# A change to a kernel

A Trainium2 kernel in raw Bass. Each change is traced through the code before it is run; then its result is given, and at the end why.

## The inputs

From the reference program:

~~~python
D_MODEL = 1024
BATCH = 1
SEQ = 256
DEPTH = 1
N_MEM = 256
ATTN_HEADS = 8
HEAD_DIM = 64
D_ATTN = ATTN_HEADS * HEAD_DIM
D_CONV = D_MODEL - D_ATTN
CONV_WIDTH = 31
Q_BLOCK = 128
MEM_HEADS = 4
MEM_HEAD_DIM = D_MODEL // MEM_HEADS
N_GROUPS = 4
EXPERTS_PER_GROUP = 8
N_EXPERTS = N_GROUPS * EXPERTS_PER_GROUP
TOP_K_IN_GROUP = 2
D_EXPERT = D_MODEL // 2
EPS = 1e-6
OFF_Q = 0
OFF_K = OFF_Q + D_ATTN
OFF_V = OFF_K + D_ATTN
OFF_F = OFF_V + D_ATTN
OFF_C = OFF_F + ATTN_HEADS
D_IN = OFF_C + 2 * D_CONV
HG_HEADS = 8
HG_DK = 128
HG_DV = 128
HG_WIDTH = HG_HEADS * HG_DK
HG_VWIDTH = HG_HEADS * HG_DV
HG_CHUNK = 64
NSA_HEADS = 16
NSA_KV = 4
NSA_GROUP = NSA_HEADS // NSA_KV
NSA_DH = 64
NSA_WIDTH = NSA_HEADS * NSA_DH
NSA_KVW = NSA_KV * NSA_DH
CMP_LEN = 32
CMP_STRIDE = 16
CMP_HIDDEN = 256
SEL_BLOCK = 64
SEL_TOPK = 16
WINDOW = 512
Q_BLOCK_2 = 64
ROPE_THETA = 500000.0
ROPE_DIM = NSA_DH // 4
D_FF = 4 * D_MODEL
PLE_DIM = 256
NEG = -1e30
N_IN = int(sum(IN_SIZES))
def setup_inputs(seed=0):
    out = dict(first_inputs(seed))
    for name, value in second_inputs(seed + 1).items():
        if name != "x":
            out[name + "_2"] = value
    return out
def setup_inputs(seed=0):
    import zlib
    import numpy as np
    out = dict(_drawn_inputs(seed))
    spreads = {}
    factors = {'b_dw': 2.804,
     'conv_ln_b': 3.82,
     'norm_mem_g': 4.055,
     'mem_norm_g': 4.771,
     'b_route_group': 21.56,
     'b_route_expert': 36.922,
     'cmp_pe_k_2': 8.0,
     'b_glu': 2.862,
     'norm_ffn_g': 8.0}
    for name, (base, spread) in spreads.items():
        noise = np.random.default_rng([zlib.crc32(name.encode()), seed]).standard_normal(out[name].shape)
        drawn = base * np.exp(spread * noise) if base else spread * noise
        out[name] = jnp.asarray(drawn.astype(out[name].dtype))
    for name, factor in factors.items():
        out[name] = (out[name] * factor).astype(out[name].dtype)
    return out
~~~

## The kernel

This version passes the check below. Parts that the changes do not touch are left out, as marked.

~~~python
from contextlib import ExitStack
import numpy as np
# ... lines 3 to 8 stand in the diff
ACT = mybir.ActivationFunctionType
AX = mybir.AxisListType
P = 128
T, D = 256, 1024
TT, KT = T // P, D // P
EPS = 1e-6
BIG = 1e30
HEADS, HEAD_DIM = 8, 64
# ... lines 17 to 32 left out
ROPE_DIM, ROPE_THETA = 16, 500000.0
# ... lines 34 to 36 left out
PAGE = 2048
# ... lines 38 to 44 left out
def shape_constants():
    cols, parts = {}, []
    def put(name, a):
        a = np.asarray(a, np.float32).reshape(P, -1)
        start = sum(x.shape[1] for x in parts)
        cols[name] = (start, start + a.shape[1])
        parts.append(a)
# ... lines 52 to 61 left out
    half = ROPE_DIM // 2
    inv = (ROPE_THETA ** (-np.arange(half) * 2.0 / ROPE_DIM)).astype(np.float32)
# ... lines 64 to 66 left out
    put("sin", to_half(np.sin(angle)))
    end = np.arange(N_CMP) * CMP_STRIDE + CMP_LEN - 1
    seen = to_half((end[None, :] <= np.arange(T)[:, None]).astype(np.float32))
    put("cmp_seen", seen)
    put("cmp_bias", (seen - 1.0) * np.float32(BIG))
    return np.concatenate(parts, 1), cols
def two_blocks_kernel(nc, d, const_cols, out):
    ctx = ExitStack()
# ... lines 75 to 80 stand in the diff
        cols = sb("cols", [P, 256])
        small = sb("small", [P, 512])
        route_w = sb("route_w", [P, KT, 36])
        route_b = sb("route_b", [P, 36])
        forget_w = sb("forget_w", [P, KT, HEADS])
        forget_b = sb("forget_b", [HEADS, 1])
        pos = sb("pos", [P, TT, EXPERTS])
        gate = sb("gate", [P, TT, EXPERTS])
        busiest = sb("busiest", [P, 1], I32)
        ps = ctx.enter_context(nc.psum_tensor("ps", [P, BANKS, 512], F32))
        sems = {}
        def sem(name):
            if name not in sems:
                sems[name] = ctx.enter_context(nc.semaphore(name))
            return sems[name]
        for b in range(BANKS):
            sem(f"bank_filled{b}"), sem(f"bank_drained{b}")
        def page(i, start=0, size=PAGE):
            if i < 12:
# ... lines 100 to 105 stand in the diff
            a, b = const_cols[name]
            return consts[:, a:b]
        ident = const("ident")
        param_col, at = {}, 0
        for name, n in PARAM_ROWS:
            param_col[name] = at
            at += n
        n_rows = at
# ... lines 114 to 120 left out
        xT = grid(page(2), KT)
# ... lines 122 to 157 left out
        nkv = ring[:, 3 * SLOT + 2 * PAGE:3 * SLOT + 2 * PAGE + TT * 1536].rearrange("p (t n) -> p t n", t=TT)
# ... lines 159 to 169 left out
        cmp_wv2 = CMP[:, 1280:1408].rearrange("p (c n) -> p c n", c=2)
        cmp_hid = CMP[:, 1408:1664]
        cmp_hidT = CMP[:, 1664:1920].rearrange("p (c n) -> p c n", c=2)
        cmp_kT = CMP[:, 1920:1980]
        cmp_v = page(13, 1024, 1024).rearrange("p (g n) -> p g n", g=NSA_KV)
        ffT = [grid(page(3 + n), KT) for n in range(4)]
        mlp_out = grid(page(7), TT)
        p_tok = grid(page(8, 0, 512), TT)
# ... lines 178 to 183 stand in the diff
        units, unit_at = [], {}
        def unit(name, src, k, n, n_slots):
            slot = len(units) % n_slots if n_slots == 6 else (len(units) - first_late) % 3
            unit_at[name] = (len(units), slot, k, n)
            units.append((name, src, slot, k, n))
        off_c = 3 * D_ATTN + HEADS
        for name, start in (("conv_g", off_c + D_CONV), ("conv_a", off_c), ("q", 0), ("k", D_ATTN), ("v", 2 * D_ATTN)):
            unit(name, rows(d["w_in"][0], KT)[:, :, start:start + 512], KT, 512, 6)
# ... lines 192 to 208 left out
        for key, w in (("branch_b", "w_branch_b_2"), ("out2_", "w_out_2")):
            for c in range(2):
                unit(f"{key}{c}", rows(d[w][0], KT)[:, :, c * 512:c * 512 + 512], KT, 512, 3)
        for c in range(8):
            unit(f"up{c}", rows(d["w_up_2"][0], KT)[:, :, c * 512:c * 512 + 512], KT, 512, 3)
        for c in range(2):
            for k in range(4):
                unit(f"down{c}{k}", rows(d["w_down_2"][0][k * D:k * D + D], KT)[:, :, c * 512:c * 512 + 512], KT, 512, 3)
# ... lines 217 to 222 stand in the diff
                before_experts = list(loads)
                loads = [v + 16 * PAIRS for v in loads]
            loads[slot] += 16
            landed_value[name] = loads[slot]
        def slot_view(slot, k, n):
            return ring[:, slot * SLOT:slot * SLOT + k * n].rearrange("p (k n) -> p k n", k=k)
        expert_w = [slot_view(expert_slot[n], *((KT, 512) if n < 4 else (4, 1024))) for n in range(6)]
        fills, unit_last_fill = {}, {}
        def filled_by(eng, name):
            n = fills[name]
            eng.wait_ge(sem(f"bank_filled{n % BANKS}"), n // BANKS + 1)
            return ps[:, n % BANKS, :]
        def drained_by(eng, *names):
            for name in names:
                n = fills[name]
                eng.wait_ge(sem(f"bank_drained{n % BANKS}"), n // BANKS + 1)
# ... lines 239 to 245 left out
        for branch, (kT, v0) in enumerate(((ksT, 768), (kwT, 1280))):
            for t in range(TT):
                for half in range(2):
                    n = len(blocks2)
                    blocks2.append(dict(
                        name=f"nsa{branch}{t}{half}", t=t, nk=P * (t + 1), n=2 + n, scale=1.0, branch=branch, half=half,
                        p=page((6, 7, 10)[n % 3], 0, HEADS * P * (t + 1)).rearrange("p (h k) -> p h k", h=HEADS),
                        pt=page((8, 12)[n % 2], 0, HEADS * P * (t + 1)).rearrange("p (n q) -> p n q", q=P),
                        q=lambda h, t=t, half=half: nq_rotT[64 * (h % 2):64 * (h % 2) + 64, 4 * half + h // 2, t * P:t * P + P],
# ... lines 255 to 260 stand in the diff
            return [stat(64 + 24 * blk["n"] + 8 * j, 8) for j in range(3)]
        with nc.Block() as block:
            @block.tensor
            def _(pe):
                def open_bank(name):
                    n = fills[name] = len(fills)
                    if n >= BANKS:
                        pe.wait_ge(sem(f"bank_drained{n % BANKS}"), n // BANKS)
                    return ps[:, n % BANKS, :]
                def close_bank(ins, name):
                    ins.then_inc(sem(f"bank_filled{fills[name] % BANKS}"), 1)
                def use(name):
                    _, slot, k, n = unit_at[name]
                    pe.wait_ge(sem(f"weights_landed{slot}"), landed_value[name])
                    return slot_view(slot, k, n)
                def feature_major(name, tag, rhs):
                    w = use(name)
                    for c in range(2):
                        bank = open_bank(f"{tag}{c}")
                        for half in range(2):
                            at = (2 * c + half) * P
                            for k in range(KT):
                                mm = nc.tensor.matmul(bank[:, half * T:half * T + T], w[:, k, at:at + P], rhs[:, k, :],
                                                      start=k == 0, stop=k == KT - 1)
                        close_bank(mm, f"{tag}{c}")
                    unit_last_fill[name] = f"{tag}1"
                def token_major(name, tag, lhs):
                    w = use(name)
                    for t in range(TT):
                        bank = open_bank(f"{tag}{t}")
# ... lines 291 to 293 left out
                        close_bank(mm, f"{tag}{t}")
                    unit_last_fill[name] = f"{tag}1"
                def transposes(tag, src):
                    for j in range(4):
                        bank = open_bank(f"{tag}{j}")
                        for k in (2 * j, 2 * j + 1):
                            for t in range(TT):
                                at = (k % 2) * T + t * P
                                mm = nc.tensor.transpose(bank[:, at:at + P], src[:, t, k * P:k * P + P], ident)
                        close_bank(mm, f"{tag}{j}")
                def turn_half(tag, src, t):
                    for f in range(2):
                        bank = open_bank(f"{tag}{t}{f}")
# ... lines 307 to 309 left out
                        close_bank(mm, f"{tag}{t}{f}")
                def half_turned(tag, t):
                    drained_by(pe, f"{tag}{t}0", f"{tag}{t}1")
                def token_pair(names, lhs, before_part):
                    w = [use(name) for name in names]
                    for t in range(TT):
                        for c, name in enumerate(names):
                            if (t, c) in before_part:
                                before_part[t, c]()
                            bank = open_bank(f"{name}{t}")
                            for k in range(KT):
                                mm = nc.tensor.matmul(bank, lhs[:, k, t * P:t * P + P], w[c][:, k, :], start=k == 0, stop=k == KT - 1)
                            close_bank(mm, f"{name}{t}")
                    for name in names:
                        unit_last_fill[name] = f"{name}1"
                def feature_pair(names, rhs, turn_second, second_turned):
                    w = [use(names[0])]
                    banks = {}
                    for t in range(TT):
                        for u, name in enumerate(names):
                            if t == 0 and u == 1:
                                turn_second()
                                w.append(use(name))
                            if t == 1 and u == 0:
                                second_turned()
                            for c in range(2):
                                if t == 0:
                                    banks[u, c] = open_bank(f"{name}{c}")
                                for half in range(2):
                                    at, to = (2 * c + half) * P, half * T + t * P
                                    for k in range(KT):
                                        mm = nc.tensor.matmul(banks[u, c][:, to:to + P], w[u][:, k, at:at + P], rhs[:, k, t * P:t * P + P],
                                                              start=k == 0, stop=k == KT - 1)
                                if t == 1:
                                    close_bank(mm, f"{name}{c}")
                    for name in names:
                        unit_last_fill[name] = f"{name}1"
# ... lines 347 to 349 left out
                def scores(blk):
                    nk = blk["nk"]
                    per = 512 // nk
                    for f in range(HEADS // per):
                        name = f"{blk['name']}S{f}"
                        bank = open_bank(name)
# ... lines 356 to 362 left out
                        close_bank(mm, name)
                def turn_probs(blk):
                    pe.wait_ge(sem("probs_ready"), blk["n"] + 1)
                    tiles = HEADS * blk["nk"] // P
                    flat = blk["p"].rearrange("p h (j k) -> p (h j) k", k=P)
                    for f in range(tiles // 4):
                        name = f"{blk['name']}T{f}"
                        bank = open_bank(name)
                        for j in range(4):
                            mm = nc.tensor.transpose(bank[:, j * P:j * P + P], flat[:, 4 * f + j, :], ident)
                        close_bank(mm, name)
                def weigh_values(blk):
                    nj = blk["nk"] // P
                    drained_by(pe, *[f"{blk['name']}T{f}" for f in range(HEADS * nj // 4)])
                    bank = open_bank(f"{blk['name']}O")
                    for n, h in enumerate(HEAD_OF):
# ... lines 379 to 381 left out
                    close_bank(mm, f"{blk['name']}O")
                pe.wait_ge(sem("consts_landed"), 16)
                pe.wait_ge(sem("params_landed"), 16 * (len(PARAM_ROWS) + 1))
                bank = open_bank("params")
                nc.tensor.transpose(bank[:, 0:n_rows], page(8, 0, P)[0:n_rows, :], ident[0:n_rows, 0:n_rows])
                close_bank(nc.tensor.transpose(bank[:, P:P + 4 * TAPS], page(8, P, P)[0:4 * TAPS, :],
# ... lines 388 to 390 left out
                feature_pair(["conv_g", "conv_a"], xT, lambda: normed_half("mixT", 1, 2), lambda: half_turned("mixT", 1))
                feature_major("q", "q", xT)
                feature_major("k", "k", xT)
                pe.wait_ge(sem("forget_landed"), 32)
                bank = open_bank("forget")
                for k in range(KT):
                    mm = nc.tensor.matmul(bank[0:HEADS, 0:T], forget_w[:, k, :], xT[:, k, :], start=k == 0, stop=k == KT - 1)
                close_bank(mm, "forget")
                token_major("v", "v", xT)
                pe.wait_ge(sem("mem_normed"), 2)
                transposes("memT", mem_normed)
                drained_by(pe, *[f"memT{j}" for j in range(4)])
                for c in range(2):
                    feature_major(f"mem_kv{c}", f"mem_k{c}", memT)
                pe.wait_ge(sem("key_bias_ready"), 1)
                drained_by(pe, "q0", "q1", "k0", "k1", "v0", "v1")
# ... lines 407 to 430 left out
                drained_by(pe, "attn1T0", "attn1T1")
# ... lines 432 to 435 left out
                drained_by(pe, "mem_q00", "mem_q01", "mem_q10", "mem_q11")
# ... lines 437 to 453 left out
                drained_by(pe, "crossT00", "crossT01", "crossT10", "crossT11")
# ... lines 455 to 461 left out
                drained_by(pe, *[f"crossO{f}" for f in range(4)])
# ... lines 463 to 484 left out
                def experts(tag, n_pairs, landed_sems, landed_base):
                    s = lambda name: sem(f"{tag}_{name}")
# ... lines 487 to 496 left out
                    def product(n, first, tiles, name):
                        for e in range(2):
                            slot = expert_slot[first + e]
                            pe.wait_ge(landed_sems[slot], landed_base[slot] + (n + 1) * 16)
# ... lines 501 to 540 left out
                landed = [sem(f"weights_landed{b}") for b in range(6)]
# ... lines 542 to 553 left out
                for c in range(2):
                    token_major(f"hg{c}", f"hg{c}", xT)
                def level(n):
                    pe.wait_ge(sem("level_ready"), n + 1)
                    if n and LEVELS[n - 1] == P:
                        src = grid(hx[n % 2], HG_HEADS)
                        for f in range(2):
                            bank = open_bank(f"level{n}_{f}")
# ... lines 562 to 564 left out
                            close_bank(mm, f"level{n}_{f}")
                        return
                    left, right = (grid(hk, HG_HEADS), grid(hq, HG_HEADS)) if n == 0 else [grid(hx[n % 2], HG_HEADS)] * 2
                    for f in range(4):
                        bank = open_bank(f"level{n}_{f}")
# ... lines 570 to 573 left out
                        close_bank(mm, f"level{n}_{f}")
                late = ["nq0", "nq1", "kv0", "kv1", "kv2", "ga0", "ga1", "gb0", "gb1"]
                for n in range(len(LEVELS) + 1):
                    token_major(late[n], late[n], xT)
                    if n == 2:
                        pe.wait_ge(sem("gates_landed"), 16)
                        bank = open_bank("sel_gates")
                        for t in range(TT):
                            for k in range(KT):
                                mm = nc.tensor.matmul(bank[:, t * 48:t * 48 + 48], xT[:, k, t * P:t * P + P], w_gates[:, k, :],
                                                      start=k == 0, stop=k == KT - 1)
                        close_bank(mm, "sel_gates")
                    level(n)
                def both_halves(key, start):
                    for f in range(2):
                        bank = open_bank(f"{key}T{f}")
# ... lines 590 to 595 left out
                        close_bank(mm, f"{key}T{f}")
                drained_by(pe, *[f"{u}{t}" for u in ("nq0", "nq1", "kv0") for t in range(TT)])
# ... lines 598 to 604 left out
                drained_by(pe, *[f"level{len(LEVELS)}_{f}" for f in range(2)])
                drained_by(pe, *[f"hi{c}{t}" for c in range(2) for t in range(TT)])
                diag = scores_diag.rearrange("p (h t q) -> p h t q", h=HG_HEADS, t=TT)
                cross = grid(scores_cross, HG_HEADS)
                for t in range(TT):
                    for f in range(2):
                        bank = open_bank(f"rec{t}{f}")
# ... lines 612 to 617 left out
                        close_bank(mm, f"rec{t}{f}")
                drained_by(pe, "kcT0", "kcT1", "vcT0", "vcT1")
                w = [use("cmp_k"), use("cmp_v")]
                bank = open_bank("cmp_hid")
# ... lines 622 to 625 left out
                close_bank(mm, "cmp_hid")
                unit_last_fill["cmp_k"] = unit_last_fill["cmp_v"] = "cmp_hid"
                drained_by(pe, *[f"nq_rotT{j}" for j in range(4)], "ksT0", "ksT1", "kwT0", "kwT1")
                scores(blocks2[0])
                scores(blocks2[1])
                drained_by(pe, "cmp_hid")
                bank = open_bank("cmp_hidT")
                for c in range(2):
                    mm = nc.tensor.transpose(bank[:, c * P:c * P + P], cmp_hid[:, c * P:c * P + P], ident)
                close_bank(mm, "cmp_hidT")
                drained_by(pe, "cmp_hidT")
                pe.wait_ge(sem("cmp_w2_landed"), 48)
                bank = open_bank("cmp_kT")
# ... lines 639 to 641 left out
                close_bank(mm, "cmp_kT")
                bank = open_bank("cmp_v")
# ... lines 644 to 647 left out
                close_bank(mm, "cmp_v")
                pe.wait_ge(sem("y_a_ready"), 1)
                transposes("y_aT", normed)
                drained_by(pe, "cmp_kT", *[f"nqT{j}" for j in range(4)])
                for t in range(TT):
                    for odd in range(2):
                        bank = open_bank(f"cmpS{t}{odd}")
# ... lines 655 to 658 left out
                        close_bank(mm, f"cmpS{t}{odd}")
                drained_by(pe, *[f"y_aT{j}" for j in range(4)])
                token_major("branch_a0", "branch_a0", y_aT)
                for t in range(TT):
                    pe.wait_ge(sem("cmp_probs_ready"), t + 1)
                    bank = open_bank(f"cmpT{t}")
# ... lines 665 to 667 left out
                    close_bank(mm, f"cmpT{t}")
                scores(blocks2[2])
                turn_probs(blocks2[0])
                drained_by(pe, "cmpT0", "cmpT1")
                pe.wait_ge(sem("cmp_v_ready"), 1)
                for t in range(TT):
                    for f in range(2):
                        bank = open_bank(f"cmpO{t}{f}")
# ... lines 676 to 678 left out
                        close_bank(mm, f"cmpO{t}{f}")
# ... lines 680 to 694 left out
                    turn_half("mergedT", mix_a, t)
                def merged_first():
                    merged(0)
                half_turned("y_bT", 0)
                token_pair(["branch_b0", "branch_b1"], y_bT,
                           {(0, 1): y_b_second, (1, 0): lambda: half_turned("y_bT", 1), (1, 1): merged_first})
                half_turned("mergedT", 0)
                token_pair(["out2_0", "out2_1"], xT, {(0, 1): lambda: merged(1), (1, 0): lambda: half_turned("mergedT", 1),
# ... lines 703 to 710 stand in the diff
                    for t in range(TT):
                        mm = nc.tensor.transpose(bank[:, k * T + t * P:k * T + t * P + P], p_tok[:, t, k * P:k * P + P], ident)
                close_bank(mm, "pT")
# ... lines 714 to 728 stand in the diff
                drained_by(pe, "pT")
                w = use("ple")
                for c in range(2):
                    for t in range(TT):
                        bank = open_bank(f"ple{c}{t}")
                        for k in range(2):
                            mm = nc.tensor.matmul(bank, pT[:, k, t * P:t * P + P], w[:, k, c * 512:c * 512 + 512], start=k == 0, stop=k == 1)
                        close_bank(mm, f"ple{c}{t}")
                unit_last_fill["ple"] = "ple11"
# ... lines 738 to 742 left out
                token_pair(["ple_gate0", "ple_gate1"], xT, {(0, 1): lambda: x_half(1), (1, 0): lambda: half_turned("pleT", 1)})
# ... lines 744 to 755 left out
            def _(dve):
                V = nc.vector
                def step(ins, name="dve_step", wait=True):
                    counted(dve, ins, name, wait)
                def drain(ins, fill, wait=False):
                    drains(dve, ins, fill, wait)
# ... lines 762 to 802 left out
                def softmax(blk):
# ... lines 804 to 810 left out
                    top, _, _ = block_stats(blk)
# ... lines 812 to 822 left out
                def inverse_sums(blk):
                    dve.wait_ge(sem("probs_ready"), blk["n"] + 1)
                    _, sums, inv = block_stats(blk)
# ... lines 826 to 832 left out
                for t in range(TT):
                    half_turned("mixT", xT, t, "norm_mix_g")
                step(V.memset(z[:, :, 0:TAPS - 1], 0.0))
                for f in range(2):
                    drained_by(dve, f"conv_g{f}")
                    bank = filled_by(dve, f"conv_a{f}")
                    for cb in (2 * f, 2 * f + 1):
                        ins = V.scalar_tensor_tensor(out=z[:, cb, TAPS - 1:ZW], in0=bank[:, (cb % 2) * T:(cb % 2) * T + T],
# ... lines 841 to 844 left out
                def convolve(taps):
                    for w in taps:
                        for cb in range(DVE_CONV):
                            dve.wait_ge(sem("dve_step"), counts["dve_step"] - DVE_CONV + 1)
                            ins = V.scalar_tensor_tensor(out=conv[:, cb, :], in0=z[:, cb, w:w + T], scalar=tap(w, cb),
# ... lines 850 to 866 left out
                step(V.tensor_tensor(log_f, tmp[:, 0, :], tmp[:, 2, :], ALU.subtract))
# ... lines 868 to 881 left out
                def attn1_out(blk):
                    t = blk["t"]
                    _, _, inv = block_stats(blk)
# ... lines 885 to 928 left out
                for t in range(TT):
                    drained_by(dve, f"crossS{t}0", f"crossS{t}1")
# ... lines 931 to 950 left out
                for t in range(TT):
# ... lines 952 to 964 left out
                    rest = r(base + 192, 32)
# ... lines 966 to 979 left out
                def experts(tag, first, n_pairs):
                    s = lambda name: sem(f"{tag}_{name}")
# ... lines 982 to 1040 left out
                e0, e1, lb, rest = stat(0, 8), stat(8, 8), stat(16, 8), stat(24, 8)
# ... lines 1042 to 1050 left out
                for c in range(2):
                    for f in range(2):
                        at = (4 * c + 2 * f) * T
                        dve.wait_ge(sem("hq_sigmoid"), 2 * c + f + 1)
                        bank = filled_by(dve, f"hq{c}{f}")
                        drain(V.scalar_tensor_tensor(out=hq[:, at:at + 512], in0=bank, scalar=P ** -0.5, in1=hx[0][:, at:at + 512],
                                                     op0=ALU.mult, op1=ALU.mult), f"hq{c}{f}", wait=True)
                drained_by(dve, "hf00", "hf01", "hf10", "hf11")
# ... lines 1059 to 1067 left out
                def level_drains(n):
                    if n and LEVELS[n - 1] == P:
                        for f in range(2):
                            bank = filled_by(dve, f"level{n}_{f}")
                            drain(V.tensor_copy(scores_cross[:, f * 512:f * 512 + 512], bank), f"level{n}_{f}")
# ... lines 1073 to 1075 left out
                    for f in range(4):
                        bank = filled_by(dve, f"level{n}_{f}")
                        dst = grid(scores_diag[:, f * 512:f * 512 + 512], 4)
                        if n == 0:
                            drain(V.tensor_tensor(dst, grid(bank, 4), wide(mask, [P, 4, P]), ALU.mult), f"level{n}_{f}", wait=True)
                        else:
                            drain(V.copy_predicated(dst, wide(mask.bitcast(U32), [P, 4, P]), grid(bank, 4)), f"level{n}_{f}", wait=True)
                half = ROPE_DIM // 2
                tmp = [grid(page(1, 256 * n, 256), TT) for n in range(4)]
                def rotate(src, dst, n):
                    for t in range(TT):
# ... lines 1087 to 1090 left out
                        a = [w[:, t, 0:n * half].rearrange("p (h e) -> p h e", e=half) for w in tmp]
                        x1, x2 = sv[:, :, 0:half], sv[:, :, half:ROPE_DIM]
# ... lines 1093 to 1096 left out
                        step(V.tensor_tensor(dv[:, :, 0:half], a[0], a[1], ALU.subtract), wait=False)
                        step(V.tensor_tensor(dv[:, :, half:ROPE_DIM], a[2], a[3], ALU.add), "rotated")
                for n, L in enumerate(LEVELS, 1):
# ... lines 1100 to 1105 left out
                    step(V.tensor_tensor(e[:, :, 0, :], mid, b[:, :, 0, :], ALU.subtract), wait=False)
                    step(V.tensor_tensor(e[:, :, 1, :], b[:, :, 1, :], mid, ALU.subtract), "exponent_ready")
# ... lines 1108 to 1111 left out
                    if n == 4:
                        dve.wait_ge(sem("gnorm_landed"), 16)
                        drained_by(dve, *[f"hg{c}{t}" for c in range(2) for t in range(TT)])
# ... lines 1115 to 1117 left out
                    if n == 5:
                        drained_by(dve, *[f"nq{c}{t}" for c in range(2) for t in range(TT)])
                        rotate(nq, nq_rot, NSA_HEADS)
                    if n in (6, 7):
                        drained_by(dve, *[f"kv{c}{t}" for c in range(3) for t in range(TT)])
# ... lines 1123 to 1125 left out
                for kv, key in enumerate("kv"):
                    for f in range(2):
                        bank = filled_by(dve, f"{key}cT{f}")
                        tokens = bank.rearrange("p (g n j u) -> p g n j u", g=2, j=8, u=2)
                        for half_ in range(2):
                            dst = windows[:, kv, half_, :, :].rearrange("p (g n) j -> p g n j", g=4)
                            for u in range(2):
                                h = slice(64 * u, 64 * u + 64)
                                pe_ = col(f"cmp_pe_{key}_2", 8 * half_, 8)[h].unsqueeze(1).unsqueeze(1)
                                ins = V.tensor_tensor(dst[h, 2 * f:2 * f + 2], tokens[h, :, half_:half_ + N_CMP, :, u],
# ... lines 1136 to 1173 left out
                for t in range(TT):
# ... lines 1175 to 1180 left out
                    step(V.tensor_tensor(live, live, wide(tops[t].unsqueeze(2), [P, NSA_HEADS, N_CMP]), ALU.subtract), "cmp_shifted")
# ... lines 1182 to 1199 left out
                def nsa_out(blk):
                    t, half_, branch = blk["t"], blk["half"], blk["branch"]
                    _, _, inv = block_stats(blk)
                    at = 16 * (branch + 1) + 8 * half_
                    in_order = inv.rearrange("p (r i) -> p r i", r=2)
                    step(V.tensor_tensor(in_order, in_order, sel_gates[:, t, at:at + 8].rearrange("p (i r) -> p r i", r=2), ALU.mult))
# ... lines 1206 to 1218 left out
                def merge(t):
                    for c in range(2):
                        bank = filled_by(dve, f"branch_b{c}{t}")
                        cut = slice(c * 512, c * 512 + 512)
# ... lines 1223 to 1225 left out
                def add_normed(src, k, t, gain, done="dve_step"):
                    scaled_norm(src, normed[:, t, :], k, t, gain, normed[:, t, :])
                    step(V.tensor_tensor(x[:, t, :], x[:, t, :], normed[:, t, :], ALU.add), done)
                for t in range(TT):
                    half_turned("y_bT", y_bT, t)
                merge(0)
                half_turned("mergedT", xT, 0)
                merge(1)
                half_turned("mergedT", xT, 1)
                dve.wait_ge(sem("gains_landed"), 48)
                for t in range(TT):
                    drained_by(dve, f"out2_0{t}", f"out2_1{t}")
# ... lines 1238 to 1249 stand in the diff
                    drained_by(dve, f"down0{t}", f"down1{t}")
                    add_normed(mlp_out, 8, t, gain_mlp, "x_ready")
                for t in range(TT):
                    half_turned("pleT", xT, t)
                for t in range(TT):
                    for c in range(2):
                        drained_by(dve, f"ple{c}{t}", f"ple_gate{c}{t}")
# ... lines 1257 to 1260 left out
            def _(act):
                S = nc.scalar
                def step(ins, name="act_step", wait=True):
                    counted(act, ins, name, wait)
                def drain(ins, fill, wait=False):
                    drains(act, ins, fill, wait)
                def half_turned(tag, dst, t, gain=None):
                    bank = filled_by(act, f"{tag}{t}0")
                    if gain is None:
                        ins = S.copy(dst[:, 0:4, t * P:t * P + P], grid(bank, 4))
# ... lines 1271 to 1274 left out
                def turned(tag, dst, gain=None):
                    for j in (0, 2):
                        bank = filled_by(act, f"{tag}{j}")
                        for k in (2 * j, 2 * j + 1):
                            src = bank[:, (k % 2) * T:(k % 2) * T + T]
                            ins = S.copy(dst[:, k, :], src) if gain is None else \
                                S.activation(dst[:, k, :], src, ACT.Copy, scale=col(gain, k))
                        drain(ins, f"{tag}{j}")
                def root(times=1):
                    for _ in range(times):
# ... lines 1285 to 1287 left out
                def exponentials(blk):
                    act.wait_ge(sem("max_ready"), blk["n"] + 1)
                    top, sums, _ = block_stats(blk)
# ... lines 1291 to 1294 left out
                def probs_turned(blk):
                    for f in range(0, HEADS * blk["nk"] // P // 4, 2):
                        bank = filled_by(act, f"{blk['name']}T{f}")
                        drain(S.copy(blk["pt"][:, 4 * f:4 * f + 4, :], grid(bank, 4)), f"{blk['name']}T{f}")
                def copy_out(fill, dst, func=ACT.Copy):
                    bank = filled_by(act, fill)
                    drain(S.activation(dst, bank, func), fill)
                root(2)
                drained_by(act, "params")
                for t in range(TT):
                    half_turned("mixT", xT, t, "norm_mix_g")
# ... lines 1306 to 1311 left out
                for f in range(2):
                    bank = filled_by(act, f"k{f}")
                    drain(S.copy(kT1[:, 2 * f:2 * f + 2, :], grid(bank, 2)), f"k{f}")
# ... lines 1315 to 1318 left out
                for t in range(TT):
                    copy_out(f"v{t}", v1[:, t, :])
# ... lines 1321 to 1323 left out
                for t in range(TT):
                    copy_out(f"mem_v0{t}", mem_v[:, t, 0:512])
# ... lines 1326 to 1332 left out
                for t in range(TT):
                    copy_out(f"mem_v1{t}", mem_v[:, t, 512:1024])
                for t in range(TT):
                    root()
                    half_turned("normT", xT, t, "norm_mem_g")
                for c in range(2):
                    bank = filled_by(act, f"mem_q{c}0")
                    drain(S.copy(qT2[:, 4 * c:4 * c + 2, :], grid(bank, 2)), f"mem_q{c}0")
# ... lines 1341 to 1350 left out
                for t in range(TT):
                    bank = filled_by(act, f"crossT{t}0")
                    drain(S.copy(prob2T[:, 0:2, :, t * P:t * P + P], bank.rearrange("p (h m q) -> p h m q", h=2, m=2)), f"crossT{t}0")
                for f in (0, 2):
                    bank = filled_by(act, f"crossO{f}")
                    drain(S.copy(oT2[:, 2 * f:2 * f + 2, :], grid(bank, 2)), f"crossO{f}")
                for t in range(TT):
                    root()
                    half_turned("ffnT", xT, t, "norm_ffn_g")
# ... lines 1360 to 1364 left out
                def experts(tag, n_pairs):
                    s = lambda name: sem(f"{tag}_{name}")
                    act.wait_ge(s("out_ready"), 2)
                    with act.Fori(0, n_pairs) as i:
# ... lines 1369 to 1371 left out
                        S.copy(hiddenT, grid(ps[:, 1, :], 4)).then_inc(s("hiddenT_ready"), 1)
                        act.wait_ge(s("spread_filled"), i + 1)
                        S.copy(spread, ps[:, 5, 0:T]).then_inc(s("spread_ready"), 1)
                        act.wait_ge(s("down_filled"), 2 * i + 2)
                        for c in range(2):
                            S.copy(expert_out[:, c * 512:c * 512 + 512], ps[:, 3 + c, :]).then_inc(s("out_ready"), 1)
# ... lines 1378 to 1382 left out
                for t in range(TT):
                    root(2)
                    if t:
                        half_turned("mix2T", xT, 0, "norm_pre_mix_2")
                half_turned("mix2T", xT, 1, "norm_pre_mix_2")
# ... lines 1388 to 1391 left out
                for c in range(2):
                    for f in range(2):
                        at = (4 * c + 2 * f) * T
                        bank = filled_by(act, f"hq{c}{f}")
                        step(S.activation(hx[0][:, at:at + 512], bank, ACT.Sigmoid), "hq_sigmoid", wait=False)
                for c in range(2):
                    for f in range(2):
                        at = (4 * c + 2 * f) * T
                        copy_out(f"hf{c}{f}", hb[:, at:at + 512], ACT.Sigmoid)
                for c in range(2):
                    for t in range(TT):
                        copy_out(f"hi{c}{t}", hv[:, t, c * 512:c * 512 + 512])
                for c in range(2):
                    for t in range(TT):
                        copy_out(f"hg{c}{t}", hg[:, t, c * 512:c * 512 + 512], ACT.Silu)
                act.wait_ge(sem("forget2_ready"), HG_HEADS)
                drained_by(act, "hq00", "hq01", "hq10", "hq11")
# ... lines 1409 to 1412 left out
                def late(n):
                    name = ["nq0", "nq1", "kv0", "kv1", "kv2", "ga0", "ga1", "gb0", "gb1"][n]
                    for t in range(TT):
# ... lines 1416 to 1424 left out
                        copy_out(f"{name}{t}", dst)
                    if n == 2:
                        bank = filled_by(act, "sel_gates")
                        drain(S.copy(sel_gates, grid(bank[:, 0:96], TT)), "sel_gates", wait=True)
# ... lines 1429 to 1432 left out
                for key, dst, n in (("nqT", nqT, 4), ("nq_rotT", nq_rotT, 4), ("ksT", ksT, 2), ("kwT", kwT, 2)):
                    for f in range(n):
                        bank = filled_by(act, f"{key}{f}")
                        drain(S.copy(dst[:, 2 * f:2 * f + 2, :], grid(bank, 2)), f"{key}{f}")
# ... lines 1437 to 1444 left out
                drain(S.copy(cmp_hidT, grid(bank[:, 0:2 * P], 2)), "cmp_hidT")
                exponentials(blocks2[1])
                drained_by(act, *[f"g{b}{c}{t}" for b in "ab" for c in range(2) for t in range(TT)])
# ... lines 1448 to 1455 left out
                for t in range(TT):
                    bank = filled_by(act, f"cmpT{t}")
                    drain(S.copy(cmp_pT[:, t, :, :], grid(bank, NSA_KV)), f"cmpT{t}")
# ... lines 1459 to 1464 left out
                half_turned("mergedT", xT, 0)
                def residual(t):
                    for c in range(2):
                        copy_out(f"out2_{c}{t}", mlp_out[:, t, c * 512:c * 512 + 512])
                        if t == 0 and c == 0:
                            half_turned("mergedT", xT, 1)
                    root(2)
# ... lines 1472 to 1484 stand in the diff
                for c in range(2):
                    for t in range(TT):
                        copy_out(f"ple{c}{t}", ple[:, t, c * 512:c * 512 + 512])
                for t in range(TT):
                    half_turned("pleT", xT, t)
                for t in range(TT):
                    for c in range(2):
                        copy_out(f"ple_gate{c}{t}", ple_gate[:, t, c * 512:c * 512 + 512], ACT.Sigmoid)
# ... lines 1493 to 1495 left out
            def _(pool):
# ... lines 1497 to 1505 left out
                for f in range(2):
                    drained_by(pool, f"conv_a{f}")
# ... lines 1508 to 1510 left out
                for w in range(1, TAPS):
                    for n, cb in enumerate(others):
                        nc.gpsimd.tensor_scalar(glu[:, cb, :], z[:, cb, w:w + T], tap(w, cb), None, ALU.mult).then_inc(sem("pool_scaled"), 1)
                    for n, cb in enumerate(others):
                        pool.wait_ge(sem("pool_scaled"), len(others) * (w - 1) + n + 1)
                        pool.wait_ge(sem("pool_added"), len(others) * (w - 1) + n + 1)
                        ins = nc.gpsimd.tensor_tensor(conv[:, cb, :], conv[:, cb, :], glu[:, cb, :], ALU.add)
# ... lines 1518 to 1534 left out
            def _(sp):
# ... lines 1536 to 1545 left out
                def load(n):
                    name, src, slot, k, w = units[n]
                    last = [m for m in range(n) if units[m][2] == slot]
                    if last and not (n >= n_early and last[-1] < n_early):
                        done = unit_last_fill[units[last[-1]][0]]
                        if isinstance(done, int):
                            sp.wait_ge(sem("down_used"), done)
                        else:
                            filled_by(sp, done)
                    sp.dma_start(slot_view(slot, k, w), src).then_inc(sem(f"weights_landed{slot}"), 16)
# ... lines 1556 to 1565 left out
                def load_pairs(tag, n_pairs, landed, first_waits):
# ... lines 1567 to 1569 left out
                    with sp.Fori(1, n_pairs) as i:
                        for which in range(6):
                            sp.wait_ge(sem(f"{tag}_{('gate', 'up', 'down')[which // 2]}_filled"), 2 * i)
                            load_expert(which, 2 * (i % PAIRS) + which % 2, landed)
                def early_done(slot):
                    last = [m for m in range(n_early) if units[m][2] == slot][-1]
                    filled_by(sp, unit_last_fill[units[last][0]])
                def experts_done(tag, n_pairs):
                    for name in ("gate", "up", "down"):
                        sp.wait_ge(sem(f"{tag}_{name}_filled"), 2 * n_pairs)
                load_pairs("moe", PAIRS, [sem(f"weights_landed{b}") for b in range(6)], early_done)
# ... lines 1581 to 1583 left out
                with sp.If(count > CAP):
                    load_pairs("more", MORE, [sem(f"more_landed{b}") for b in range(6)], lambda slot: None)
# ... lines 1586 to 1614 left out
~~~

## The check

Each version is built for the chip and then run in the instruction-level simulator with its race detector on. The run must end, and the outputs must be finite and agree with the reference within bounds. A version can fail by a data race, a semaphore race, a deadlock, NaN or inf, wrong values, a read of memory that it has not written, or a refusal by the build. The simulator fills memory that was never written with NaN and refuses most reads of bytes that still belong to an earlier tile.

## Change 1, to the kernel above

~~~diff
--- before.py
+++ after.py
@@ -3,6 +3,7 @@
 import concourse.bass as bass
 from concourse import mybir
 F32 = mybir.dt.float32
+F32R = mybir.dt.float32r
 I32 = mybir.dt.int32
 U32 = mybir.dt.uint32
 ALU = mybir.AluOpType
@@ -75,6 +76,8 @@
     with ctx:
         sb = lambda name, shape, dt=F32: ctx.enter_context(nc.sbuf_tensor(name, shape, dt))
         n_const = d["consts"].shape[1]
+        with ExitStack() as names:
+            parts_of_page = [names.enter_context(nc.sbuf_tensor(f"parts{n}", [P, PAGE], F32R)) for n in range(24)]
         ring = sb("ring", [P, 6 * SLOT])
         arena = sb("arena", [P, 12 * PAGE])
         consts = sb("consts", [P, n_const])
@@ -100,6 +103,8 @@
                 return arena[:, i * PAGE + start:i * PAGE + start + size]
             at = 3 * SLOT + (i - 12) * PAGE
             return ring[:, at + start:at + start + size]
+        def parts(i):
+            return parts_of_page[12 + i if i < 12 else i - 6][:, :]
         def grid(flat, a):
             return flat.rearrange("p (a b) -> p a b", a=a)
         def const(name):
@@ -178,6 +183,10 @@
         pT = grid(page(8, 512, 512), TT)
         ple = grid(page(9), TT)
         ple_gate = grid(page(10), TT)
+        x_high, x_rest = [grid(parts(n), KT) for n in (9, 10)]
+        ff_high = [grid(parts(14 + n), KT) for n in range(4)]
+        ff_rest = [grid(parts(3 + n), KT) for n in range(4)]
+        w_high = [grid(parts(n), KT // 2) for n in (11, 2)]
         gain_final, gain_mix = page(5, 0, 1024), page(12, 0, 1024)
         gain_mlp, gain_ple = page(12, 1024, 1024), page(13, 0, 1024)
         rows = lambda w, k: w.rearrange("(k p) n -> p k n", k=k)
@@ -217,6 +226,7 @@
         unit("ple", rows(d["w_ple_2"][0], 2), 2, D, 3)
         for c in range(2):
             unit(f"ple_gate{c}", rows(d["w_ple_gate_2"][0], KT)[:, :, c * 512:c * 512 + 512], KT, 512, 3)
+        split_units = [f"up{c}" for c in range(2, 8)] + [f"down{c}{k}" for c in range(2) for k in range(4)]
         landed_value, loads = {}, [0] * 6
         for n, (name, _, slot, _, _) in enumerate(units):
             if n == n_early:
@@ -255,6 +265,11 @@
                         k=lambda h, nk, kT=kT, half=half: kT[64 * (h % 2):64 * (h % 2) + 64, 2 * half + h // 4, 0:nk],
                         v=lambda h, j, v0=v0, half=half: nkv[:, j, v0 + (2 * half + h // 4) * 64:v0 + (2 * half + h // 4) * 64 + 64],
                         bias=False))
+        def split_half(name, h):
+            _, slot, k, n = unit_at[name]
+            return slot_view(slot, k, n)[:, 4 * h:4 * h + 4, :]
+        def rest_half(name, h):
+            return grid(parts_of_page[2 * unit_at[name][1] + h][:, :], 4)
         def stat(k, n):
             return small[:, k:k + n]
         def block_stats(blk):
@@ -703,8 +718,28 @@
                                                       (1, 1): lambda: normed_half("mlpT", 0, 9)})
                 half_turned("mlpT", 0)
                 feature_pair(["up0", "up1"], xT, lambda: normed_half("mlpT", 1, 10), lambda: half_turned("mlpT", 1))
+                def part_pairs(name, h, high, rest):
+                    pe.wait_ge(sem("rest_ready"), 2 * split_units.index(name) + h + 1)
+                    w = w_high[h], rest_half(name, h)
+                    return [(w[0], high), (w[1], high), (w[0], rest)]
                 for c in range(2, 8):
-                    feature_major(f"up{c}", f"up{c}", xT)
+                    banks = [open_bank(f"up{c}{f}") for f in range(2)]
+                    if c == 2:
+                        pe.wait_ge(sem("x_rest_ready"), 1)
+                    for h in range(2):
+                        pairs = part_pairs(f"up{c}", h, x_high, x_rest)
+                        for f in range(2):
+                            for half in range(2):
+                                at = (2 * f + half) * P
+                                for k in range(4):
+                                    for n, (w, v) in enumerate(pairs):
+                                        mm = nc.tensor.matmul(banks[f][:, half * T:half * T + T], w[:, k, at:at + P], v[:, 4 * h + k, :],
+                                                              start=h + k + n == 0, stop=h == 1 and k == 3 and n == 2)
+                            if h:
+                                close_bank(mm, f"up{c}{f}")
+                        if h == 0:
+                            mm.then_inc(sem("first_half_used"), 1)
+                    unit_last_fill[f"up{c}"] = f"up{c}1"
                 pe.wait_ge(sem("p_landed"), 16)
                 bank = open_bank("pT")
                 for k in range(2):
@@ -714,15 +749,19 @@
                 for c in range(2):
                     tiles = [open_bank(f"down{c}{t}") for t in range(TT)]
                     for k4 in range(4):
-                        w = use(f"down{c}{k4}")
                         if c == 0:
                             pe.wait_ge(sem("ff_ready"), 4 * k4 + 4)
-                        for t in range(TT):
-                            for k in range(KT):
-                                mm = nc.tensor.matmul(tiles[t], ffT[k4][:, k, t * P:t * P + P], w[:, k, :],
-                                                      start=k4 == 0 and k == 0, stop=k4 == 3 and k == KT - 1)
-                            if k4 == 3:
-                                close_bank(mm, f"down{c}{t}")
+                        for h in range(2):
+                            pairs = part_pairs(f"down{c}{k4}", h, ff_high[k4], ff_rest[k4])
+                            for t in range(TT):
+                                for k in range(4):
+                                    for n, (w, v) in enumerate(pairs):
+                                        mm = nc.tensor.matmul(tiles[t], v[:, 4 * h + k, t * P:t * P + P], w[:, k, :],
+                                                              start=k4 + h + k + n == 0, stop=k4 == 3 and h == 1 and k == 3 and n == 2)
+                                if k4 == 3 and h == 1:
+                                    close_bank(mm, f"down{c}{t}")
+                            if h == 0:
+                                mm.then_inc(sem("first_half_used"), 1)
                         if k4 < 3:
                             mm.then_inc(sem("down_used"), 1)
                         unit_last_fill[f"down{c}{k4}"] = f"down{c}1" if k4 == 3 else 3 * c + k4 + 1
@@ -1238,12 +1277,28 @@
                     add_normed(mlp_out, 0, t, gain_mix)
                     normalize_half(x, normed, 4, t)
                     half_turned("mlpT", xT, t, "norm_pre_mlp_2")
+                def split_rest(u, h):
+                    dve.wait_ge(sem("high_ready"), 2 * u + h + 1)
+                    w = split_half(split_units[u], h)
+                    step(V.tensor_tensor(rest_half(split_units[u], h), w, w_high[h].bitcast(F32), ALU.subtract), "rest_ready", wait=False)
+                dve.wait_ge(sem("x_high_ready"), 1)
+                step(V.tensor_tensor(x_rest, xT, x_high.bitcast(F32), ALU.subtract), "x_rest_ready")
                 for c in range(8):
-                    for f in range(2):
+                    u = max(c - 1, 0)
+                    blocks = [ffT[c // 2][:, 4 * (c % 2) + 2 * f:4 * (c % 2) + 2 * f + 2, :] for f in range(2)]
+                    highs, rests = [[part[c // 2][:, 4 * (c % 2) + 2 * f:4 * (c % 2) + 2 * f + 2, :] for f in range(2)]
+                                    for part in (ff_high, ff_rest)]
+                    for f in range(2):
+                        if c != 1:
+                            split_rest(u, f)
                         drained_by(dve, f"up{c}{f}")
-                        k = 4 * (c % 2) + 2 * f
-                        dst = ffT[c // 2][:, k:k + 2, :]
-                        step(V.tensor_tensor(dst, dst, dst, ALU.mult), "ff_ready", wait=False)
+                        step(V.tensor_tensor(blocks[f], blocks[f], blocks[f], ALU.mult), "ff_squared", wait=False)
+                    for f in range(2):
+                        dve.wait_ge(sem("ff_high_ready"), 2 * c + f + 1)
+                        step(V.tensor_tensor(rests[f], blocks[f], highs[f].bitcast(F32), ALU.subtract), "ff_ready", wait=False)
+                for u in range(7, len(split_units)):
+                    for h in range(2):
+                        split_rest(u, h)
                 bank = filled_by(dve, "pT")
                 drain(V.tensor_copy(pT, grid(bank, 2)), "pT")
                 for t in range(TT):
@@ -1472,13 +1527,39 @@
                     half_turned("mlpT", xT, t, "norm_pre_mlp_2")
                 residual(0)
                 residual(1)
+                def split_high(u, h):
+                    name = split_units[u]
+                    _, slot, _, _ = unit_at[name]
+                    act.wait_ge(sem(f"weights_landed{slot}"), landed_value[name])
+                    if h == 0 and u:
+                        act.wait_ge(sem("first_half_used"), u)
+                    if h == 1:
+                        done = unit_last_fill[split_units[u - 1] if u else "up1"]
+                        if isinstance(done, int):
+                            act.wait_ge(sem("down_used"), done)
+                        else:
+                            filled_by(act, done)
+                    step(S.copy(w_high[h], split_half(name, h)), "high_ready", wait=False)
+                drained_by(act, "mlpT01", "mlpT11")
+                step(S.copy(x_high, xT), "x_high_ready", wait=False)
+                act.wait_ge(sem("x_rest_ready"), 1)
                 for c in range(8):
-                    for f in range(2):
-                        k = 4 * (c % 2) + 2 * f
+                    u = max(c - 1, 0)
+                    blocks = [slice(4 * (c % 2) + 2 * f, 4 * (c % 2) + 2 * f + 2) for f in range(2)]
+                    for f in range(2):
+                        if c != 1:
+                            split_high(u, f)
                         bank = filled_by(act, f"up{c}{f}")
-                        drain(S.activation(ffT[c // 2][:, k:k + 2, :], grid(bank, 2), ACT.Relu), f"up{c}{f}")
-                copy_out("down00", mlp_out[:, 0, 0:512])
-                copy_out("down01", mlp_out[:, 1, 0:512])
+                        drain(S.activation(ffT[c // 2][:, blocks[f], :], grid(bank, 2), ACT.Relu), f"up{c}{f}")
+                    for f in range(2):
+                        act.wait_ge(sem("ff_squared"), 2 * c + f + 1)
+                        step(S.copy(ff_high[c // 2][:, blocks[f], :], ffT[c // 2][:, blocks[f], :]), "ff_high_ready", wait=False)
+                for u in range(7, len(split_units)):
+                    for h in range(2):
+                        split_high(u, h)
+                        if u == 11 and h == 0:
+                            copy_out("down00", mlp_out[:, 0, 0:512])
+                            copy_out("down01", mlp_out[:, 1, 0:512])
                 for t in range(TT):
                     copy_out(f"down1{t}", mlp_out[:, t, 512:1024])
                     root()
~~~

### Trace

1. Hunks in order.
 - `F32R` is a new dtype name.
 - `parts_of_page`: 24 F32R tensors of [P, PAGE], entered and left before `ring` and `arena` are allocated.
 - `parts(i)` maps a page to one of them.
 - `x_high`/`x_rest` are pages 9/10, `ff_high` 14–17, `ff_rest` 3–6, `w_high` 11 and 2.
 - `split_units` lists up2..up7, then down00..down13.
 - `split_half` and `rest_half` are views of a weight slot.
 - PE: up2..7 and all down products become three-term F32R sums, with new waits `rest_ready` and `x_rest_ready` and a new increment `first_half_used`. The `use` wait of these units goes.
 - DVE: `split_rest`, `x_rest`, `ff_squared`, and `ff_ready` moved to the rest.
 - ACT: `split_high`, `x_high`, `ff_high_ready`, and moved `copy_out` calls for down00/down01.

2. Do the alias names cover the right bytes? A page is 2048×4 = 8192 bytes, and 24 pages make 196608. A slot of KT*512 = 4096 floats is two pages, so `ring` is pages 0..11 of the region and `arena` 12..23. `page(i)` for i<12 is arena page i, index 12+i. For i≥12 the offset 3*SLOT is six pages, index 6+(i-12) = i-6. `parts` returns exactly these. This presumes that the freed space is handed out again from the same base; the allocator's code is not printed. `rest_half` uses 2*slot+h, the same half of the slot that `split_half` gives, so the rest overwrites the weight element for element.

3. Are the operands legal and written as F32R? `w_high`, `x_high` and `ff_high` are written by `S.copy` into F32R views, and the three rests by `V.tensor_tensor` into F32R views. Both matmul operands are F32R with fp32 PSUM output. Each bank is 512 fp32. The subtraction inputs are bitcast to F32, the same width. The terms wh·vh, wr·vh and wh·vr leave out only wr·vr, which is small. Start is true only at h=k=n=0. In the up product the second `half` also starts in the same bank, clearing only bits: on h=0 half 0 finishes its h=0 terms, then half 1 starts and clears the whole bank's bits, then h=1 returns to half 0 columns without start. That needs a closer look.

4. The PSUM page states that `first_mm` clears `has_written` over the whole 2 KiB bank × the quadrants written, and a later matmul without it overwrites where the bit is clear. Trip up2, f=0:
 - h=0, half=0, k=0, n=0: start, columns 0:256; eleven more accumulate.
 - h=0, half=1, k=0, n=0: `start=h + k + n == 0` is true, columns 256:512. The bits of columns 0:256 are cleared; their data stays.
 - h=1, half=0, k=0, n=0: start false, columns 0:256, bits clear. The product overwrites the h=0 partial sum. The following terms accumulate on it.

 Half 0 therefore ends with only the contraction over k=4..7, half 1 with all eight. Does the passing `feature_pair` do likewise? There `to = half*T + t*P` and each group runs all KT terms before the next group starts, so no open group is cleared. `feature_major` also completes each group. Only the new loop puts h outside half. On trn2 the zero region can only be Size2048, so nothing narrows it.

5. How large is the effect? For f=0 and f=1 of every c in 2..7, columns 0:256 (the feature block `2f`) lose half of their contraction. That is half of the features of up2..up7, then Relu and squared, and these feed all down products. On a chip the result is wrong with no error, by the PSUM page, and far from the reference. The simulator follows the written bits of PSUM.

6. Down loop: `tiles[t]` is a full bank per t, start only at `k4 + h + k + n == 0`, one start per bank. Nothing is cleared there.

7. Could a deadlock come first? Units: c=0 splits u=0, c=1 none, c=2 u=1, c=7 u=6, then 7..13.
 - ACT c=0 f=1 waits for fill `up11`; `feature_pair` opened its four banks earlier, so it does not need `up01` drained.
 - c=2: `first_half_used` ≥ 1 comes from up2's first half, which needs `rest_ready` ≥ 1 from c=0.
 - c=7: waits for up7's first half (count 6), whose rest was made at c=6.
 - u=7: `first_half_used` ≥ 7 and `down_used` ≥ 1, both from down00; u=10 waits for fill `down01`; u=11 for `down_used` ≥ 4 = 3+0+1.
 - `ff_ready` still rises by two per c, giving 4 at c=1 and 16 at c=7.

 No cycle appears; the late drains of `down00`, `down01` and `pT` come before any reuse of those banks.

8. Races. `w_high[0]` is rewritten after `first_half_used` ≥ u, `w_high[1]` after the previous unit is done. Page 2 is also `xT`: its first overwrite follows `x_rest_ready` and fill `up11`, so all readers are finished. Weight slots are reloaded only after the last matmul, which followed both splits. ACT's Relu output is read by ACT only after `ff_squared`.

9. One open place: `drained_by(act, "mlpT01", "mlpT11")` names the other half's drains, which are DVE's if its `half_turned` takes the second bank. `S.copy(x_high, xT)` also reads blocks 0:4 that ACT itself wrote from `mlpT10`. No printed wait covers that write. The end of ACT's `half_turned` (lines 1271 to 1274) is left out, so whether it waits is not visible. Elsewhere ACT issues `drained_by(act, *[f"g{b}{c}{t}"...` before it goes on, although `late` itself copies those fills. The Vector page measures stale same-engine reads without a semaphore, one after a ScalarE accumulator. This is a possible race, resting on unseen lines.

10. Weighing. The cleared bits in the up loop rest on printed lines alone, `start=h + k + n == 0` inside `for half` inside `for h`, and occur on every schedule. The ACT read of `xT` is a possible race whose deciding line is hidden; if it is unguarded the race detector would report it earlier. The forecast is finite wrong values from half the features of up2..up7, with the race as the alternative.

Verdict before the run: it gives wrong values (chance of passing: 4 in 100).

### Result

The version failed with a data race.

~~~text
RaceCondition: Single-core race (core 0)
READ(arena) without proper synchronization with prior op WRITE(arena) which is Activation instruction #356, but this READ is only synchronized with Activation instructions through #355.
Prior Instruction I-6399 : ACT Activation wait:S[bank_filled0]>=35 out=[dt.float32@arena_set+4224:[[24576, 128], [1, 128]]] in=[dt.float32@ps_set:[[4096, 128], [1, 128]], 0, dt.float32@cols_set+40:[[256, 128], [1, 1]], 0] func=ActivationFunctionType.Copy 
Current Instruction I-6405 : ACT TensorCopy wait:S[bank_drained1]>=35 out=[dt.float32r@parts21_set:[[2048, 128], [1, 2048]]] in=[dt.float32@arena_set+4096:[[24576, 128], [1, 2048]]]  update:S[x_high_ready]++1
~~~

## Trying a fix

Step 9 holds: I-6399, ACT #356, writes xT at arena+4224 for `mlpT10` (bank 0), and I-6405 reads arena+4096 after waiting only for bank_drained1>=35, `mlpT11`; ACT must await `mlpT10` too. Step 4's second start per bank is mended too: one start, one stop per bank.

~~~diff
--- before.py
+++ after.py
@@ -735,5 +735,5 @@
                                     for n, (w, v) in enumerate(pairs):
                                         mm = nc.tensor.matmul(banks[f][:, half * T:half * T + T], w[:, k, at:at + P], v[:, 4 * h + k, :],
-                                                              start=h + k + n == 0, stop=h == 1 and k == 3 and n == 2)
+                                                              start=h + half + k + n == 0, stop=h == 1 and half == 1 and k == 3 and n == 2)
                             if h:
                                 close_bank(mm, f"up{c}{f}")
@@ -1541,5 +1541,5 @@
                             filled_by(act, done)
                     step(S.copy(w_high[h], split_half(name, h)), "high_ready", wait=False)
-                drained_by(act, "mlpT01", "mlpT11")
+                drained_by(act, "mlpT01", "mlpT10", "mlpT11")
                 step(S.copy(x_high, xT), "x_high_ready", wait=False)
                 act.wait_ge(sem("x_rest_ready"), 1)
~~~

The wait for `mlpT10` needs bank_drained0>=35, which ACT's own last copy of that fill raises, so it cannot block. With one start per bank, the first write of columns 256:512 meets clear bits and overwrites, and h=1 adds to both halves. Risks: a check on accumulation groups may want a start for each column range, and hidden earlier users of pages 9 to 11 or 14 to 17 may race. Passing is more likely than not. Chance of passing: 70 in 100.

The patched version passed the check.

The run confirms both patched places together: the check passes, with no race on `xT` and values within bounds. It does not test either hunk alone, and the patched version was not run on a chip. The patch cures both faults and keeps the three-term split, the loop order and the overlap between engines. That ACT's last copy raises the drain of `mlpT10` is likely only, since the end of `half_turned` is left out.

## Why change 1 failed

Two rules decide the case. By the message, issue order on ACT does not synchronise a read with an earlier write of the same engine: a wait has to cover that write. Before the change these lines were safe because PE, the reader of this `xT`, waited in `half_turned` for both banks of each half.

By the PSUM page, a start clears the written bits of the whole bank in the quadrants written, so column ranges whose groups are open together may have one start between them. `feature_major` and `feature_pair` were protected because each range finished all its terms before the next range started.

Harm of the `xT` race on a chip is unclear. The Vector page measures stale same-engine reads on DVE, and on ScalarE for an accumulator output, and notes that an intervening DVE operation removes the effect. The lost half of the contraction would be met on a chip.

The trace in hindsight. Step 9 reached the pair, "No printed wait covers that write", and then set it aside because the end of ACT's `half_turned` is not printed. Step 10 ranked it below step 4 as only possible.

Printed lines made it likely. ACT's `drain(ins, fill, wait=False)` does not wait by default, and the sibling `turned` ends with `drain(ins, f"{tag}{j}")`, without `wait=True`. Step 9 also noted that ACT elsewhere waits on drains that it makes itself. Together these say that a same-engine reader needs a wait that covers its own drains, by name or through another engine's wait, or an explicit drain.

The race also comes earlier than step 4's loop. The copy into `x_high` increments `x_high_ready`, and DVE's `x_rest` subtraction and then PE's up2 loop wait on that chain.

Step 4's fault is sound by the PSUM page, but the check stopped at the race before any values were compared. The patched version mends both at once and passes, so no run shows the wrong values by themselves.

To carry over. When an engine gains a read of a buffer that it partly fills itself, list every fill behind that buffer, its own included, and check that a wait before the read covers each one, by name or through another engine's wait.
